# Initial values and wait thresholds of eight hand-over semaphores shared by the Scalar, Vector and Tensor engines

A Trainium2 kernel in raw Bass, reviewed for correctness before it was run.

## The reference

~~~python
import math
import jax, jax.numpy as jnp
from jax import lax
import numpy as np
D_MODEL = 2048
BATCH = 1
SEQ = 256
DEPTH = 1
CHUNK = 64
EPS = 1e-6
M_HEADS = 8
M_HEAD_DIM = D_MODEL // M_HEADS
M_WIDTH = M_HEADS * M_HEAD_DIM
M_CONV = 4
A_HEADS = 8
A_QK_DIM = D_MODEL // (2 * A_HEADS * 2) * 2
A_V_DIM = 2 * A_QK_DIM
A_QK_WIDTH = A_HEADS * 2 * A_QK_DIM
A_WIDTH = A_HEADS * A_V_DIM
Q_BLOCK = 128
ALIBI_SLOPES = 2.0 ** (-8.0 * np.arange(1, A_HEADS + 1) / A_HEADS)
D_FF = 5632
FF_CONV = 3
IN_SIZES = (2 * M_WIDTH,
            M_WIDTH,
            M_WIDTH,
            2 * M_HEADS,
            A_QK_WIDTH,
            A_QK_WIDTH,
            A_WIDTH,
            2 * D_MODEL)
IN_TOTAL = int(sum(IN_SIZES))
IN_SPLITS = [int(s) for s in np.cumsum(IN_SIZES)[:-1]]
kernel_name = 'hybrid_mlstm_diffattn_convffn'
def rmsnorm(x, g):
    xf = x.astype(jnp.float32)
    y = xf * lax.rsqrt(jnp.mean(xf * xf, axis=-1, keepdims=True) + EPS)
    return (y * g.astype(jnp.float32)).astype(x.dtype)
def head_rmsnorm(x, g):
    H, Dh = x.shape[2], x.shape[3]
    return rmsnorm(x, g.reshape(H, Dh))
def causal_dwconv(x, w, b):
    K, C = w.shape
    y = lax.conv_general_dilated(x, w[:, None, :].astype(x.dtype), window_strides=(1,),
                                 padding=[(K - 1, 0)], dimension_numbers=('NWC', 'WIO', 'NWC'),
                                 feature_group_count=C)
    return y + b.astype(x.dtype)
def mlstm_chunkwise(q, k, v, i_pre, logf):
    B, S, H, Dk = q.shape
    Dv = v.shape[-1]
    N = S // CHUNK
    f32 = jnp.float32
    def to_chunks(t):
        t = t.astype(f32).reshape((B, N, CHUNK, H) + t.shape[3:])
        return jnp.moveaxis(t, (1, 3), (0, 2))
    tri = jnp.tril(jnp.ones((CHUNK, CHUNK), bool))
    def step(carry, inp):
        C, n, m = carry
        qc, kc, vc, ic, fc = inp
        b = jnp.cumsum(fc, axis=-1)
        a = b + m[..., None]
        dmat = b[..., :, None] - b[..., None, :] + ic[..., None, :]
        dmat = jnp.where(tri, dmat, -jnp.inf)
        m_t = jnp.maximum(a, jnp.max(dmat, axis=-1))
        w_ts = jnp.exp(dmat - m_t[..., None])
        w_inter = jnp.exp(a - m_t)
        s_qk = jnp.einsum('bhtd,bhsd->bhts', qc, kc) * w_ts
        num = (jnp.einsum('bhts,bhsv->bhtv', s_qk, vc)
               + w_inter[..., None] * jnp.einsum('bhtk,bhkv->bhtv', qc, C))
        den = jnp.sum(s_qk, axis=-1) + w_inter * jnp.einsum('bhtk,bhk->bht', qc, n)
        h = num / jnp.maximum(jnp.abs(den), jnp.exp(-m_t))[..., None]
        b_last = b[..., -1]
        logw_s = b_last[..., None] - b + ic
        m_new = jnp.maximum(b_last + m, jnp.max(logw_s, axis=-1))
        ws = jnp.exp(logw_s - m_new[..., None])
        decay = jnp.exp(b_last + m - m_new)
        kw = kc * ws[..., None]
        C_new = decay[..., None, None] * C + jnp.einsum('bhsk,bhsv->bhkv', kw, vc)
        n_new = decay[..., None] * n + jnp.sum(kw, axis=2)
        return (C_new, n_new, m_new), h
    init = (jnp.zeros((B, H, Dk, Dv), f32), jnp.zeros((B, H, Dk), f32), jnp.zeros((B, H), f32))
    xs = (to_chunks(q) * (Dk ** -0.5), to_chunks(k), to_chunks(v), to_chunks(i_pre), to_chunks(logf))
    _, h = lax.scan(step, init, xs)
    return jnp.moveaxis(h, (0, 2), (1, 3)).reshape(B, S, H, Dv)
def diff_attention(q, k, v, lam):
    B, S, H, _, Dk = q.shape
    scale = Dk ** -0.5
    slopes = jnp.asarray(ALIBI_SLOPES, jnp.float32)
    lam = lam.astype(jnp.float32)
    outs = []
    for j in range(S // Q_BLOCK):
        start, end = j * Q_BLOCK, (j + 1) * Q_BLOCK
        qpos = jnp.arange(start, end)
        kpos = jnp.arange(end)
        s = jnp.einsum('bqhcd,bshcd->bhcqs', q[:, start:end], k[:, :end]).astype(jnp.float32) * scale
        dist = jnp.abs(qpos[:, None] - kpos[None, :]).astype(jnp.float32)
        allowed = (kpos[None, :] // CHUNK) <= (qpos[:, None] // CHUNK)
        s = jnp.where(allowed, s - slopes[:, None, None, None] * dist, -1e30)
        p = jax.nn.softmax(s, axis=-1)
        attn = p[:, :, 0] - lam * p[:, :, 1]
        outs.append(jnp.einsum('bhqs,bshd->bqhd', attn.astype(v.dtype), v[:, :end]))
    return jnp.concatenate(outs, axis=1)
def setup_inputs(seed: int = 0) -> dict:
    key = jax.random.key(seed)
    ks = jax.random.split(key, 24)
    f32 = jnp.float32
    def nrm(k, shape, scale):
        return jax.random.normal(k, shape, f32) * scale
    def gain(k, n):
        return 1.0 + nrm(k, (DEPTH, n), 0.02)
    b_i = nrm(ks[3], (DEPTH, M_HEADS), 0.1)
    b_f = jnp.linspace(3.0, 6.0, M_HEADS, dtype=f32)[None, :] + nrm(ks[4], (DEPTH, M_HEADS), 0.1)
    return {
        'x': nrm(ks[0], (BATCH, SEQ, D_MODEL), 1.0),
        'g_pre_mix': gain(ks[1], D_MODEL),
        'w_in': nrm(ks[2], (DEPTH, D_MODEL, IN_TOTAL), D_MODEL ** -0.5),
        'b_gates': jnp.concatenate([b_i, b_f], axis=-1),
        'm_conv_w': nrm(ks[5], (DEPTH, M_CONV, 2 * M_WIDTH), M_CONV ** -0.5),
        'm_conv_b': nrm(ks[6], (DEPTH, 2 * M_WIDTH), 0.02),
        'm_head_norm': gain(ks[7], M_WIDTH),
        'lambda_q1': nrm(ks[8], (DEPTH, A_QK_DIM), 0.1),
        'lambda_k1': nrm(ks[9], (DEPTH, A_QK_DIM), 0.1),
        'lambda_q2': nrm(ks[10], (DEPTH, A_QK_DIM), 0.1),
        'lambda_k2': nrm(ks[11], (DEPTH, A_QK_DIM), 0.1),
        'a_head_norm': gain(ks[12], A_WIDTH),
        'w_branch_m': nrm(ks[13], (DEPTH, M_WIDTH, D_MODEL), M_WIDTH ** -0.5),
        'w_branch_a': nrm(ks[14], (DEPTH, A_WIDTH, D_MODEL), A_WIDTH ** -0.5),
        'w_out': nrm(ks[15], (DEPTH, D_MODEL, D_MODEL), D_MODEL ** -0.5),
        'g_post_mix': gain(ks[16], D_MODEL),
        'g_pre_ffn': gain(ks[17], D_MODEL),
        'w_up': nrm(ks[18], (DEPTH, D_MODEL, 2 * D_FF), D_MODEL ** -0.5),
        'ffn_conv_w': nrm(ks[19], (DEPTH, FF_CONV, 2 * D_FF), FF_CONV ** -0.5),
        'ffn_conv_b': nrm(ks[20], (DEPTH, 2 * D_FF), 0.02),
        'w_down': nrm(ks[21], (DEPTH, D_FF, D_MODEL), D_FF ** -0.5),
        'g_post_ffn': gain(ks[22], D_MODEL),
    }
def reference(x, g_pre_mix, w_in, b_gates, m_conv_w, m_conv_b, m_head_norm,
              lambda_q1, lambda_k1, lambda_q2, lambda_k2, a_head_norm,
              w_branch_m, w_branch_a, w_out, g_post_mix, g_pre_ffn,
              w_up, ffn_conv_w, ffn_conv_b, w_down, g_post_ffn):
    B, S, _ = x.shape
    for l in range(DEPTH):
        lam_init = 0.8 - 0.6 * math.exp(-0.3 * l)
        h = rmsnorm(x, g_pre_mix[l])
        proj = h @ w_in[l]
        m_qk, m_v, m_o, m_if, a_q, a_k, a_v, merge = jnp.split(proj, IN_SPLITS, axis=-1)
        m_qk = jax.nn.silu(causal_dwconv(m_qk, m_conv_w[l], m_conv_b[l]))
        m_q, m_k = jnp.split(m_qk, 2, axis=-1)
        m_if = m_if.astype(jnp.float32) + b_gates[l].astype(jnp.float32)
        i_pre, f_pre = jnp.split(m_if, 2, axis=-1)
        hm = mlstm_chunkwise(m_q.reshape(B, S, M_HEADS, M_HEAD_DIM),
                             m_k.reshape(B, S, M_HEADS, M_HEAD_DIM),
                             m_v.reshape(B, S, M_HEADS, M_HEAD_DIM),
                             i_pre, jax.nn.log_sigmoid(f_pre))
        hm = head_rmsnorm(hm, m_head_norm[l]).reshape(B, S, M_WIDTH).astype(x.dtype)
        y_m = (jax.nn.sigmoid(m_o) * hm) @ w_branch_m[l]
        lam = (jnp.exp(jnp.dot(lambda_q1[l].astype(jnp.float32), lambda_k1[l].astype(jnp.float32)))
               - jnp.exp(jnp.dot(lambda_q2[l].astype(jnp.float32), lambda_k2[l].astype(jnp.float32)))
               + lam_init)
        ha = diff_attention(a_q.reshape(B, S, A_HEADS, 2, A_QK_DIM),
                            a_k.reshape(B, S, A_HEADS, 2, A_QK_DIM),
                            a_v.reshape(B, S, A_HEADS, A_V_DIM), lam)
        ha = head_rmsnorm(ha, a_head_norm[l]) * (1.0 - lam_init)
        y_a = ha.reshape(B, S, A_WIDTH) @ w_branch_a[l]
        g_m, g_a = jnp.split(jax.nn.sigmoid(merge), 2, axis=-1)
        mix = (g_m * y_m + g_a * y_a) @ w_out[l]
        x = x + rmsnorm(mix, g_post_mix[l])
        h = rmsnorm(x, g_pre_ffn[l])
        u = causal_dwconv(h @ w_up[l], ffn_conv_w[l], ffn_conv_b[l])
        gate, val = jnp.split(u, 2, axis=-1)
        y = (jax.nn.gelu(gate, approximate=True) * val) @ w_down[l]
        x = x + rmsnorm(y, g_post_ffn[l])
    return x
_drawn_inputs = setup_inputs
def setup_inputs(seed=0):
    import zlib
    import numpy as np
    out = dict(_drawn_inputs(seed))
    spreads = {}
    factors = {'m_conv_b': 8.0,
     'm_head_norm': 6.09,
     'a_head_norm': 4.23,
     'g_post_mix': 3.504,
     'g_pre_ffn': 3.415,
     'ffn_conv_b': 3.428,
     'g_post_ffn': 4.887}
    for name, (base, spread) in spreads.items():
        noise = np.random.default_rng([zlib.crc32(name.encode()), seed]).standard_normal(out[name].shape)
        drawn = base * np.exp(spread * noise) if base else spread * noise
        out[name] = __import__('jax').numpy.asarray(drawn.astype(out[name].dtype))
    for name, factor in factors.items():
        out[name] = (out[name] * factor).astype(out[name].dtype)
    return out
~~~

## The kernel before

This version passed the check below.

Parts that the change does not touch are left out, as marked.

~~~python
from contextlib import ExitStack
import numpy as np
import concourse.bass as bass
from concourse import mybir
F32 = mybir.dt.float32
F32R = mybir.dt.float32r
ALU = mybir.AluOpType
ACT = mybir.ActivationFunctionType
AX_X = mybir.AxisListType.X
ds = bass.ds
P = 128
T = 256
TB = T // P
D = 2048
KT = D // P
HEADS = 8
HD = D // HEADS
QKD = 128
DFF = 5632
FT = DFF // P
CHUNK = 64
EPS = 1e-6
LAM_INIT = 0.2
SCALE_A = float(QKD) ** -0.5
M_Q, M_K, M_V, M_O = 0, D, 2 * D, 3 * D
M_IF = 4 * D
A_Q = M_IF + 2 * HEADS
A_K, A_V, G_M, G_A = A_Q + D, A_Q + 2 * D, A_Q + 3 * D, A_Q + 4 * D
RING = 4
UNIT = 1024
LOOKAHEAD = 3
UNITS_CHUNK = KT // 2
TURNS_MIX, U_MIX = 4, 8 * UNITS_CHUNK
TURNS_BR, U_BR = 4, 3 * UNITS_CHUNK
TURNS_OUT, U_OUT = KT // 4, 8
TURNS_UP, U_UP = DFF // 512, 2 * UNITS_CHUNK
TURNS_DOWN, U_DOWN = FT // 4, 8
BASE_MIX = 0
BASE_BR = BASE_MIX + TURNS_MIX * U_MIX
BASE_OUT = BASE_BR + TURNS_BR * U_BR
BASE_UP = BASE_OUT + TURNS_OUT * U_OUT
BASE_DOWN = BASE_UP + TURNS_UP * U_UP
UNITS = BASE_DOWN + TURNS_DOWN * U_DOWN
C_MCW, C_MCB = 0, 128
C_GPM, C_GMH, C_GAH, C_GPF = 160, 176, 192, 208
C_FCW, C_FCB = 224, 488
C_ALL = 576
X_MS, S_MS = 0, 4
S_ID, S_ALIBI, S_TRI, S_SLOPE, S_ALL = 0, 128, 512, 640, 648
# ... lines 50 to 61 left out
def build_layer(nc, x, g_pre_mix, w_in, b_gates, m_conv_w, m_conv_b, m_head_norm, lambda_q1, lambda_k1,
# ... lines 63 to 68 left out
    gates_dram = nc.dram_tensor("gates_dram", [T, 2 * HEADS], F32, kind="Internal").ap()
    rows_dram = nc.dram_tensor("rows_dram", [3, HEADS, T], F32, kind="Internal").ap()
    ctx = ExitStack()
    with ctx:
        def sb(name, shape, dt=F32, stack=ctx):
            return stack.enter_context(nc.sbuf_tensor(name, shape, dt))
        def sem(name):
            return ctx.enter_context(nc.semaphore(name))
# ... lines 77 to 130 left out
        ps = ctx.enter_context(nc.psum_tensor("ps", [P, 8, 512], F32))
# ... lines 132 to 193 left out
        m_onT = sem("m_onT")
        m_gated = sem("m_gated")
        m_hi = sem("m_hi")
        m_done = sem("m_done")
        ga_read = sem("ga_read")
        bm_read = sem("bm_read")
        ba_read = sem("ba_read")
        y_ready = sem("y_ready")
        ks_h = sem("ks_h")
        ks_done = sem("ks_done")
# ... lines 204 to 212 left out
        gate_tanh = sem("gate_tanh")
        gate_read = sem("gate_read")
        val_read = sem("val_read")
        act_ready = sem("act_ready")
        fin_ready = sem("fin_ready")
        stored = sem("stored")
# ... lines 219 to 224 left out
        def _(sp):
# ... lines 226 to 232 left out
            for b in range(TB):
                sp.dma_start(gm[:].rearrange("p (b k) t -> p b (k t)", b=TB)[:, b, :], x_v[:, b, :]).then_inc(x_loaded[b], 16)
            with sp.Fori(1, TURNS_MIX + 1) as turn:
                for c, base in enumerate((A_Q, A_K, A_V, M_Q, M_K, M_V, M_O, G_M)):
                    for i in range(UNITS_CHUNK):
                        u = c * UNITS_CHUNK + i
                        load(turn * U_MIX + (u - U_MIX), u % RING, chunk_unit(u, w_in_v, turn * 512 + (base - 512)))
            with sp.Fori(1, TURNS_BR + 1) as turn:
                for c, (view, base) in enumerate(((w_in_v, G_A), (w_bm_v, 0), (w_ba_v, 0))):
                    for i in range(UNITS_CHUNK):
                        u = c * UNITS_CHUNK + i
                        load(turn * U_BR + (BASE_BR - U_BR + u), u % RING, chunk_unit(u, view, turn * 512 + (base - 512)))
            with sp.Fori(1, TURNS_OUT + 1) as turn:
                for u in range(U_OUT):
                    half = u % 2 * UNIT
                    load(turn * U_OUT + (BASE_OUT - U_OUT + u), u % RING,
                         (raw[:, u % RING:u % RING + 1, :], w_out_v[:, ds(turn * 4 + (u // 2 - 4), 1), half:half + UNIT]))
            with sp.Fori(1, TURNS_UP + 1) as turn:
                for u in range(U_UP):
                    col = turn * 512 + ((DFF if u >= UNITS_CHUNK else 0) - 512)
                    load(turn * U_UP + (BASE_UP - U_UP + u), u % RING, chunk_unit(u, w_up_v, col))
            with sp.Fori(1, TURNS_DOWN + 1) as turn:
# ... lines 255 to 263 left out
        def _(pool):
# ... lines 265 to 283 left out
            PADS = 128
# ... lines 285 to 325 left out
            with nc.allow_non_contiguous_dma("gates by token, a few thousand elements"):
                for which in range(2):
                    for b in range(TB):
                        pool.dma_start(um[:, which, b, :], rows_dram[1 + which][:, b * P:(b + 1) * P].rearrange("h p -> p h")
                                       ).then_inc(gates_ready, 16)
                        pool.wait_ge(gates_ready, 32 + 16 * (2 * which + b))
            with pool.Fori(0, TURNS_MIX) as g:
                pool.wait_ge(a_ss, g + 1)
                root(ss[:, 4:8], ss[:, 0:4], 1).then_inc(a_rs, 1)
# ... lines 335 to 352 left out
        def _(scalar):
# ... lines 354 to 362 left out
            def banks(lo, n, k):
                return ps[:, lo:lo + n, :].rearrange("p b (t c) -> p (b t) c", c=k)
            def norm_tiles(count, gain):
                for k in range(KT):
                    if k % 2 == 0:
                        scalar.wait_ge(h_psum, (count + k) // 2 + 1)
                    ins = copy(h_hi[:, k, :], ps[:, tile_bank(k), k % 2 * T:k % 2 * T + T],
                               scale=chan[:, gain + k:gain + k + 1])
                    if k % 2:
                        ins.then_inc(h_hi_done, 1)
            def mean_square(b, src, junk, column, done):
                nc.scalar.activation(junk, src, ACT.Square, scale=float(D) ** -0.5,
                                     accum_out=stat[:, column + b:column + b + 1]).then_inc(done, 1)
            nc.scalar.sem_inc(read_act, 2)
            scalar.dma_start(shp[:], consts).then_inc(shp_loaded, 16)
            stage = prob[:].rearrange("p a b -> p (a b)").rearrange("p (k c) -> p k c", c=P)
            for row, (k, vec) in ((0, (1, m_conv_b)), (32, (1, g_pre_mix)), (48, (1, m_head_norm)), (64, (1, a_head_norm)),
                                  (80, (1, g_pre_ffn)), (0, (5, ffn_conv_b))):
                n = vec.shape[1] // P
                scalar.dma_start(stage[row:row + n, k, :], vec[0].rearrange("(r c) -> r c", c=P)).then_inc(rows_loaded, 16)
            scalar.dma_start(stage[:, 0, :], m_conv_w[0].rearrange("j (r c) -> (j r) c", c=P)).then_inc(rows_loaded, 16)
            for j in range(3):
                scalar.dma_start(stage[0:88, 2 + j, :], ffn_conv_w[0][j].rearrange("(r c) -> r c", c=P)).then_inc(rows_loaded, 16)
            wif_raw = v[:, 0, 0:KT * 2 * HEADS].rearrange("p (k c) -> p k c", c=2 * HEADS)
            scalar.dma_start(wif_raw, w_in_v[:, :, M_IF:M_IF + 2 * HEADS]).then_inc(wif_loaded, 16)
            scalar.dma_start(gbias[:], b_gates[0].partition_broadcast(P)).then_inc(lam_loaded, 16)
            lams = on[:].rearrange("p a b c -> p (a b c)")
            for i, vec in enumerate((lambda_q1, lambda_q2, lambda_k1, lambda_k2)):
                scalar.dma_start(lams[:, i * QKD:(i + 1) * QKD], vec[0].partition_broadcast(P)).then_inc(lam_loaded, 16)
# ... lines 392 to 412 left out
            def conv_terms(g, c, pair, dst, tiles):
                for t in tiles:
                    tile = g * 4 + (t + (KT if c == 4 else 0))
                    nc_in = ps[:, 2 * pair + t // 2, t % 2 * T:t % 2 * T + T]
                    ins = nc.scalar.activation(dst[:, t, :], nc_in, ACT.Identity, bias=chan[:, ds(tile + C_MCB, 1)],
                                               scale=chan[:, ds(tile + (C_MCW + 96), 1)])
                ins.then_inc(conv_bias, 1)
            with scalar.Fori(0, TURNS_MIX) as g:
                for u in range(U_MIX):
# ... lines 422 to 458 left out
                    if u in (31, 32, 39, 40):
                        c = 3 if u < 35 else 4
                        dst = qT if c == 3 else kT
                        t0 = 0 if u % 8 == 7 else 2
                        if t0 == 0:
                            scalar.wait_ge(pe_done, g * U_MIX + units_done(u))
                        conv_terms(g, c, c % 2, dst, (t0, t0 + 1))
                    if u in (33, 41):
                        dst = qT if u == 33 else kT
                        scalar.wait_ge(conv_sum, g * 4 + (2 if u == 33 else 4))
                        nc.scalar.activation(prob[:].rearrange("p a b -> p (a b)")[:, 0:4 * T],
                                             dst[:].rearrange("p t c -> p (t c)"), ACT.Tanh, scale=0.5).then_inc(conv_tanh, 1)
# ... lines 471 to 478 left out
                        scalar.wait_ge(pe_done, g * U_MIX + units_done(u))
                        copy(v[:], banks(2, 2, 512)).then_inc(read_act, 1)
                    if u == 50:
                        scalar.wait_ge(m_num, g + 1)
                        for j in range(2):
                            for b in range(TB):
                                ins = nc.scalar.activation(on[:, b, j, :], ps[:, 6 + j, b * HD:b * HD + HD], ACT.Square,
                                                           scale=float(HD) ** -0.5, accum_out=ss[:, 8 + 2 * j + b:9 + 2 * j + b])
                        nc.scalar.activation(floor2[:], um[:, 1, :, ds(g * 2, 2)].rearrange("p b j -> p j b"), ACT.Exp,
                                             scale=-2.0).then_inc(m_ss, 1)
                    if u == 55:
                        scalar.wait_ge(pe_done, g * U_MIX + units_done(u))
                        nc.scalar.activation(og[:], banks(0, 2, T), ACT.Tanh, scale=0.5).then_inc(read_act, 1)
                    if u == 56:
                        scalar.wait_ge(m_gated, g + 1)
                        tmp = prob[:].rearrange("p a b -> p (a b)")[:, 0:4 * T].rearrange("p (t c) -> p t c", c=T)
                        for t in range(4):
                            ins = nc.scalar.activation(hm_hi[:, ds(g * 4 + t, 1), :], tmp[:, t:t + 1, :], ACT.Copy,
                                                       scale=chan[:, ds(g * 4 + (C_GMH + t), 1)])
                        ins.then_inc(m_hi, 1)
                    if u == 63:
                        scalar.wait_ge(pe_done, g * U_MIX + units_done(u))
                        nc.scalar.activation(gm[:, ds(g * 4, 4), :], banks(2, 2, T), ACT.Tanh, scale=0.5).then_inc(read_act, 1)
            with scalar.Fori(0, TURNS_BR) as g:
                for u in range(U_BR):
                    split_ahead(g, U_BR, BASE_BR, u)
                    if u == 7:
                        scalar.wait_ge(pe_done, g * U_BR + units_done(BASE_BR + u))
                        scalar.wait_ge(y_ready, g)
                        nc.scalar.activation(ga[:], banks(4, 2, T), ACT.Tanh, scale=0.5).then_inc(ga_read, 1)
            def rows_phase(turns, per_turn, base, src, scale, last_phase):
                for k in range(2):
                    copy(ks_hi[:, k:k + 1, :], src[:, k:k + 1, :], scale=scale).then_inc(ks_h, 1)
                def turn(g, last):
                    for u in range(per_turn):
                        if not (last and last_phase and u + LOOKAHEAD >= per_turn):
                            split_ahead(g, per_turn, base, u)
                        k = u // 2 + 2
                        if u % 2 == 0 and not (last and k >= 4):
                            copy(ks_hi[:, k % RING:k % RING + 1, :], src[:, ds(g * 4 + k, 1), :], scale=scale).then_inc(ks_h, 1)
                with scalar.Fori(0, turns - 1) as g:
                    turn(g, False)
                turn(turns - 1, True)
            scalar.wait_ge(y_ready, TURNS_BR)
            scalar.dma_start(x1[:], x_v).then_inc(xres_loaded, 16)
            scalar.dma_start(gpost[:], g_post_mix[0].partition_broadcast(P)).then_inc(gpost_loaded, 16)
            rows_phase(TURNS_OUT, U_OUT, BASE_OUT, y, 0.5, False)
            for b in range(TB):
                scalar.wait_ge(pe_done, units_done(BASE_UP - 1))
                mean_square(b, ps[:, 4 * b:4 * b + 4, :].rearrange("p b c -> p (b c)"), xn[:, b, :], S_MS, mix_ms)
            for b in range(TB):
                scalar.wait_ge(x1_ready, b + 1)
                mean_square(b, x1[:, b, :], xn[:, b, :], X_MS, x_ms)
            norm_tiles(KT, C_GPF)
            def up_terms(g, first_tile, pair, dst):
                for t in range(4):
                    tile = g * 4 + (first_tile + t)
                    ins = nc.scalar.activation(dst[:, t, :], ps[:, 2 * pair + t // 2, t % 2 * T:t % 2 * T + T], ACT.Identity,
                                               bias=chan[:, ds(tile + C_FCB, 1)], scale=chan[:, ds(tile + (C_FCW + 176), 1)])
                ins.then_inc(up_bias, 1)
            with scalar.Fori(0, TURNS_UP) as g:
                for u in range(U_UP):
                    split_ahead(g, U_UP, BASE_UP, u)
                    if u == 7:
                        scalar.wait_ge(pe_done, g * U_UP + units_done(BASE_UP + u))
                        scalar.wait_ge(act_ready, g)
                        up_terms(g, 0, 0, gate)
                    if u == 8:
                        scalar.wait_ge(gate_read, g + 1)
                        nc.scalar.activation(poly[:, 0:4, :], gate[:, 0:4, :], ACT.Square).then_inc(gate_sq, 1)
                    if u == 10:
                        scalar.wait_ge(gate_arg, g + 1)
                        nc.scalar.activation(poly[:, 0:4, :], poly[:, 0:4, :], ACT.Tanh,
                                             scale=(2.0 / np.pi) ** 0.5).then_inc(gate_tanh, 1)
                    if u == 15:
                        scalar.wait_ge(pe_done, g * U_UP + units_done(BASE_UP + u))
                        up_terms(g, FT, 1, gate[:, 4:8, :])
            scalar.wait_ge(act_ready, TURNS_UP)
            scalar.dma_start(gpost[:], g_post_ffn[0].partition_broadcast(P)).then_inc(gpost_loaded, 16)
            rows_phase(TURNS_DOWN, U_DOWN, BASE_DOWN, act, 1.0, True)
            for b in range(TB):
                scalar.wait_ge(pe_done, units_done(UNITS - 1))
                mean_square(b, ps[:, 4 * b:4 * b + 4, :].rearrange("p b c -> p (b c)"), xn[:, b, :], S_MS, mix_ms)
        @block.vector
        def _(vec):
            def stt(out_ap, in0, scalar, in1, op0, op1):
                return nc.vector.scalar_tensor_tensor(out=out_ap, in0=in0, scalar=scalar, in1=in1, op0=op0, op1=op1)
            def split(n, slot):
                vec.wait_ge(hi_done, n + 1)
                nc.vector.tensor_tensor(w_lo[:, slot, :], raw[:, slot, :], w_hi[:, slot, :].bitcast(F32),
                                        ALU.subtract).then_inc(lo_done, 1)
            def split_ahead(turn, per_turn, base, u):
                u += LOOKAHEAD
                split(turn * per_turn + (base + u), u % RING)
            def norm_tiles(count, gain):
                for k in range(KT):
                    if k % 2 == 0:
                        vec.wait_ge(h_hi_done, (count + k) // 2 + 1)
                    stt(h_lo[:, k, :], ps[:, tile_bank(k), k % 2 * T:k % 2 * T + T], chan[:, gain + k:gain + k + 1],
                        h_hi[:, k, :].bitcast(F32), ALU.mult, ALU.subtract).then_inc(h_done, 1)
            nc.vector.sem_inc(raw_free, RING)
            vec.wait_ge(chan_raw, 1)
            nc.vector.tensor_scalar(chan[:, C_GMH:C_GMH + KT], chan[:, C_GMH:C_GMH + KT], 0.5, None, ALU.mult)
            nc.vector.tensor_scalar(chan[:, C_GAH:C_GAH + KT], chan[:, C_GAH:C_GAH + KT], 1.0 - LAM_INIT, None,
                                    ALU.mult).then_inc(chan_ready, 1)
            xin = gm[:].rearrange("p (b k) t -> p b (k t)", b=TB)
            for b in range(TB):
                vec.wait_ge(x_rs, b + 1)
                nc.vector.tensor_scalar(xin[:, b, :], xin[:, b, :], stat[:, X_MS + 2 + b:X_MS + 3 + b], None,
                                        ALU.mult).then_inc(xn_ready, 1)
            vec.wait_ge(wif_h, 1)
            wif_raw = v[:, 0, 0:KT * 2 * HEADS].rearrange("p (k c) -> p k c", c=2 * HEADS)
            nc.vector.tensor_tensor(wif_lo[:], wif_raw, wif_hi[:].bitcast(F32), ALU.subtract).then_inc(wif_ready, 1)
            for u in range(LOOKAHEAD):
                split(u, u)
            norm_tiles(0, C_GPM)
            vec.wait_ge(lam_loaded, 16 * 5)
            vec.wait_ge(gates_psum, 1)
            nc.vector.tensor_tensor(gts[:], ps[:, 7, 0:4 * HEADS].rearrange("p (b c) -> p b c", b=TB),
                                    gbias[:].unsqueeze(1).broadcast_to([P, TB, 2 * HEADS]), ALU.add).then_inc(gates_sb, 1)
            lams = on[:].rearrange("p a b c -> p (a b c)")
            nc.vector.tensor_tensor(lams[:, 512:768], lams[:, 0:256], lams[:, 256:512], ALU.mult)
            vec.drain()
            nc.vector.reduce_sum(lam[:, 0:2], lams[:, 512:768].rearrange("p (a c) -> p a c", a=2), AX_X).then_inc(lam_dots, 1)
            vec.wait_ge(gates_exp, 1)
            nc.vector.tensor_scalar(gtmp[:], gtmp[:], 1.0, None, ALU.add).then_inc(gates_abs, 1)
            vec.wait_ge(lam_exp, 1)
            stt(lam[:, 2:3], lam[:, 1:2], -LAM_INIT, lam[:, 0:1], ALU.add, ALU.subtract)
# ... lines 607 to 610 left out
            def conv_taps(g, c, pair, dst, tiles, taps, first_tile, weight, stride):
# ... lines 612 to 619 left out
                return ins
            with vec.Fori(0, TURNS_MIX) as g:
                for u in range(U_MIX):
                    split_ahead(g, U_MIX, BASE_MIX, u)
                    if u in (18, 19):
# ... lines 625 to 628 left out
                        vec.drain()
                        nc.vector.reduce_max(mx[:, j, 0, :], prob[:, 2 * j:2 * j + 2, 0:128], AX_X)
                        nc.vector.reduce_max(mx[:, j, 1, :], prob[:, 2 * j:2 * j + 2, 128:384], AX_X)
                        vec.drain()
                        nc.vector.tensor_scalar(mx[:, j, :, :], mx[:, j, :, :], -SCALE_A, None, ALU.mult).then_inc(a_max, 1)
                    if u in (20, 21):
                        j = u - 20
                        vec.wait_ge(a_exp, g * 2 + (j + 1))
                        nc.vector.reciprocal(sm[:, j, :, :], sm[:, j, :, :])
                        vec.drain()
                        nc.vector.tensor_scalar(sm[:, j, :, 1:2], sm[:, j, :, 1:2], lam[:, 2:3], None, ALU.mult)
                        for blk, (c0, c1) in enumerate(((0, 128), (128, 384))):
                            nc.vector.tensor_scalar(prob[:, 2 * j, c0:c1], prob[:, 2 * j, c0:c1], sm[:, j, blk, 0:1], None, ALU.mult)
                        vec.drain()
                        for blk, (c0, c1) in enumerate(((0, 128), (128, 384))):
# ... lines 644 to 646 left out
                    if u == 26:
                        vec.wait_ge(a_rs, g + 1)
                        for j in range(2):
                            for b in range(TB):
                                ins = nc.vector.tensor_scalar(on[:, b, j, :], ps[:, 6 + j, b * HD:b * HD + HD],
                                                              ss[:, 4 + 2 * j + b:5 + 2 * j + b], None, ALU.mult)
                        ins.then_inc(a_on, 1)
# ... lines 654 to 660 left out
                    if u in (31, 32, 39, 40):
                        c = 3 if u < 35 else 4
                        t0 = 0 if u % 8 == 7 else 2
                        vec.wait_ge(conv_bias, g * 4 + ((c - 3) * 2 + t0 // 2 + 1))
                        ins = conv_taps(g, c, c % 2, qT if c == 3 else kT, (t0, t0 + 1), 4, (c - 3) * KT, C_MCW, 32)
                        ins.then_inc(conv_sum, 1)
                        if t0 == 2:
                            vec.drain().then_inc(read_dve, 1)
                    if u in (34, 42):
                        dst = (qT if u == 34 else kT)[:].rearrange("p t c -> p (t c)")
                        vec.wait_ge(conv_tanh, g * 2 + (1 if u == 34 else 2))
                        stt(dst, flat[:, 0:4 * T], 1.0, dst, ALU.add, ALU.mult).then_inc(qk_ready, 1)
                    if u == 42:
                        vec.drain()
                        vec.wait_ge(gates_ready, 80)
                        for j in range(2):
                            row = neg_g[:, ds(g * 2 + j, 1), :]
                            w3 = prob[:, j, :].rearrange("p (b c) -> p b c", c=P)
                            nc.vector.tensor_tensor(w3[:, 0:3:2, :], row.rearrange("p a (b c) -> p (a b) c", c=P), tri, ALU.add)
                            ins = nc.vector.tensor_copy(prob[:, j:j + 1, P:2 * P], row[:, :, P:2 * P])
                        ins.then_inc(m_arg, 1)
                    if u == 44:
# ... lines 683 to 688 left out
                    if u == 50:
                        vec.wait_ge(m_num, g + 1)
                        nc.vector.tensor_copy(den2[:], ps[:, 4:6, 384:386])
                        vec.drain()
                        nc.vector.tensor_tensor(den2[:], den2[:], den2[:], ALU.mult)
                        vec.drain()
                        vec.wait_ge(m_ss, g + 1)
                        nc.vector.tensor_tensor(den2[:], den2[:], floor2[:], ALU.max).then_inc(m_d2, 1)
                    if u == 51:
                        vec.wait_ge(m_rs, g + 1)
                        for j in range(2):
                            for b in range(TB):
                                ins = nc.vector.tensor_scalar(on[:, b, j, :], ps[:, 6 + j, b * HD:b * HD + HD],
                                                              ss[:, 12 + 2 * j + b:13 + 2 * j + b], None, ALU.mult)
                        ins.then_inc(m_on, 1)
                    if u == 56:
                        vec.wait_ge(m_onT, g + 1)
                        vec.wait_ge(read_act, g * 6 + 7)
                        stt(flat[:, 0:4 * T].rearrange("p (a b) -> p a b", a=2), og[:].rearrange("p (a t) c -> p a (t c)", a=2),
                            1.0, ps[:, 4:6, :], ALU.add, ALU.mult).then_inc(m_gated, 1)
                    if u == 57:
                        vec.wait_ge(m_hi, g + 1)
# ... lines 711 to 713 left out
                                      hm_hi[:, ds(g * 4 + t, 1), :].bitcast(F32), ALU.mult, ALU.subtract)
                        ins.then_inc(m_done, 1)
            def halves(ap):
                return ap.rearrange("p (a t) c -> p a (t c)", a=2)
            with vec.Fori(0, TURNS_BR) as g:
                for u in range(U_BR):
                    split_ahead(g, U_BR, BASE_BR, u)
                    if u == 15:
                        vec.wait_ge(pe_done, g * U_BR + units_done(BASE_BR + u))
                        vec.wait_ge(read_act, 6 * TURNS_MIX + 2)
                        stt(halves(y[:, ds(g * 4, 4), :]), halves(gm[:, ds(g * 4, 4), :]), 1.0, ps[:, 0:2, :],
                            ALU.add, ALU.mult).then_inc(bm_read, 1)
                    if u == 23:
                        vec.wait_ge(pe_done, g * U_BR + units_done(BASE_BR + u))
                        vec.wait_ge(ga_read, g + 1)
                        stt(halves(y_tmp[:]), halves(ga[:]), 1.0, ps[:, 2:4, :], ALU.add, ALU.mult).then_inc(ba_read, 1)
                        vec.drain()
                        nc.vector.tensor_tensor(y[:, ds(g * 4, 4), :], y[:, ds(g * 4, 4), :], y_tmp[:], ALU.add).then_inc(y_ready, 1)
            def rows_phase(turns, per_turn, base, src, scale, last_phase, tiles_before):
                def lo(k, slot, count):
                    vec.wait_ge(ks_h, count)
                    stt(ks_lo[:, slot:slot + 1, :], src[:, k, :], scale, ks_hi[:, slot:slot + 1, :].bitcast(F32),
                        ALU.mult, ALU.subtract).then_inc(ks_done, 1)
                for k in range(2):
                    lo(slice(k, k + 1), k, tiles_before + k + 1)
                def turn(g, last):
                    for u in range(per_turn):
                        if not (last and last_phase and u + LOOKAHEAD >= per_turn):
                            split_ahead(g, per_turn, base, u)
# ... lines 743 to 749 left out
            def residual(b, count, dst, done):
# ... lines 751 to 753 left out
                vec.drain()
                nc.vector.tensor_tensor(dst[:, b, :], x1[:, b, :], xn[:, b, :], ALU.add).then_inc(done, 1)
            vec.wait_ge(gpost_loaded, 16)
            vec.wait_ge(xres_loaded, 16)
            for b in range(TB):
                residual(b, 0, x1, x1_ready)
            for b in range(TB):
                vec.wait_ge(x_rs, TB + b + 1)
                nc.vector.tensor_scalar(xn[:, b, :], x1[:, b, :], stat[:, X_MS + 2 + b:X_MS + 3 + b], None,
                                        ALU.mult).then_inc(xn_ready, 1)
            norm_tiles(KT, C_GPF)
            with vec.Fori(0, TURNS_UP) as g:
                for u in range(U_UP):
                    split_ahead(g, U_UP, BASE_UP, u)
                    if u == 7:
                        vec.wait_ge(up_bias, g * 2 + 1)
                        conv_taps(g, 0, 0, gate, range(4), 3, 0, C_FCW, 88).then_inc(gate_read, 1)
                    if u == 9:
                        vec.wait_ge(gate_sq, g + 1)
                        nc.vector.tensor_scalar(poly[:, 0:4, :], poly[:, 0:4, :], 0.044715, 1.0, ALU.mult, ALU.add)
                        vec.drain()
                        nc.vector.tensor_tensor(poly[:, 0:4, :], poly[:, 0:4, :], gate[:, 0:4, :], ALU.mult).then_inc(gate_arg, 1)
                    if u == 11:
                        vec.wait_ge(gate_tanh, g + 1)
                        stt(gate[:, 0:4, :], poly[:, 0:4, :], 1.0, gate[:, 0:4, :], ALU.add, ALU.mult)
                    if u == 15:
                        vec.wait_ge(up_bias, g * 2 + 2)
                        conv_taps(g, 1, 1, gate[:, 4:8, :], range(4), 3, FT, C_FCW, 88).then_inc(val_read, 1)
                        vec.drain()
                        stt(act[:, ds(g * 4, 4), :], gate[:, 0:4, :], 0.5, gate[:, 4:8, :], ALU.mult, ALU.mult).then_inc(act_ready, 1)
            rows_phase(TURNS_DOWN, U_DOWN, BASE_DOWN, act, 1.0, True, KT)
            vec.wait_ge(gpost_loaded, 32)
# ... lines 786 to 788 left out
        def _(pe):
# ... lines 790 to 830 left out
            def heads_out():
# ... lines 832 to 835 left out
                return last
            nc.tensor.sem_inc(pe_done, RING)
            stage = prob[:].rearrange("p a b -> p (a b)").rearrange("p (k c) -> p k c", c=P)
            pe.wait_ge(shp_loaded, 16)
# ... lines 840 to 852 left out
            with pe.Fori(0, TURNS_MIX) as g:
                for u in range(U_MIX):
                    c = u // UNITS_CHUNK
                    if u % UNITS_CHUNK == 0:
                        if c in (5, 6):
                            pe.wait_ge(read_dve, g * 2 + (c - 4))
                        else:
                            pe.wait_ge(read_act, g * 6 + (c + 1 if c < 5 else 6))
                    ready(g * U_MIX + (BASE_MIX + u))
                    if c in (2, 5):
                        unit_tokens(u, c % 2)
                    else:
                        unit_channels(u, c % 2, h_hi, h_lo)
                    if u == 17:
                        pe.wait_ge(read_act, g * 6 + 4)
                        pe.wait_ge(m_gated, g)
                        pe.wait_ge(gates_sb, 1)
                        for j in range(2):
                            for m in range(2):
                                q, k = qT[:, 2 * j + m, :], kT[:, 2 * j + m, :]
                                bank = 4 + 2 * j + m
                                nc.tensor.matmul(ps[:, bank, 0:P], q[:, 0:P], k[:, 0:P], start=True, stop=True)
                                last = nc.tensor.matmul(ps[:, bank, P:P + T], q[:, P:T], k[:, 0:T], start=True, stop=True)
                            last.then_inc(a_score, 1)
                    if u == 22:
                        pe.wait_ge(a_prob, g * 2 + 2)
                        for j in range(2):
                            for b in range(3):
                                last = nc.tensor.transpose(ps[:, 4 + j, b * P:(b + 1) * P], prob[:, 2 * j, b * P:(b + 1) * P], ident)
                        last.then_inc(a_probT, 1)
# ... lines 883 to 904 left out
                        for j in range(2):
                            head_values(prob[:, 2 + j, :], j)
                            for b, parts in ((0, (0,)), (1, (1, 2))):
                                for i, part in enumerate(parts):
                                    last = nc.tensor.matmul(ps[:, 4 + j, 384 + b:385 + b], prob[:, 2 + j, part * P:(part + 1) * P],
                                                            ones[:], start=i == 0, stop=i == len(parts) - 1)
                        last.then_inc(m_num, 1)
                    if u == 54:
                        pe.wait_ge(m_on, g + 1)
                        heads_out().then_inc(m_onT, 1)
            with pe.Fori(0, TURNS_BR) as g:
                for u in range(U_BR):
                    c = u // UNITS_CHUNK
                    if u == 0:
                        pe.wait_ge(ga_read, g)
                        pe.wait_ge(m_gated, TURNS_MIX)
                    if u == 8:
                        pe.wait_ge(bm_read, g)
                        pe.wait_ge(read_act, 6 * TURNS_MIX + 1)
                        pe.wait_ge(m_done, TURNS_MIX)
                    if u == 16:
                        pe.wait_ge(ba_read, g)
                        pe.wait_ge(read_act, 6 * TURNS_MIX + 2)
                        pe.wait_ge(a_done, TURNS_MIX)
                    ready(g * U_BR + (BASE_BR + u))
                    unit_channels(u, (2, 0, 1)[c], *((h_hi, h_lo), (hm_hi, hm_lo), (ha_hi, ha_lo))[c])
            def rows_phase(turns, per_turn, base, tiles_before, bank_waits):
                def turn(g, first, last):
                    for u in range(per_turn):
                        if first and u < 2:
                            bank_waits(u)
                        if u % 2 == 0:
                            pe.wait_ge(ks_done, g * 4 + (tiles_before + u // 2 + 1))
                        ready(g * per_turn + (base + u))
                        slot, kslot = u % RING, u // 2 % RING
                        for b in range(TB):
# ... lines 941 to 943 left out
                                    o = ps[:, 4 * b + u % 2 * 2 + n, :]
                                    ins = nc.tensor.matmul(o, act_part, w_hi[:, slot, n * 512:n * 512 + 512],
                                                           start=first and u < 2 and part == 0,
                                                           stop=last and u >= per_turn - 2 and part == 1, skip_group_check=True)
                                    if part == 0:
                                        ins = nc.tensor.matmul(o, act_part, w_lo[:, slot, n * 512:n * 512 + 512],
                                                               start=False, stop=False, skip_group_check=True)
                        ins.then_inc(pe_done, 1)
                turn(0, True, False)
                with pe.Fori(1, turns - 1) as g:
                    turn(g, False, False)
                turn(turns - 1, False, True)
            def out_banks(u):
                if u == 0:
                    pe.wait_ge(ga_read, TURNS_BR)
                    pe.wait_ge(bm_read, TURNS_BR)
                    pe.wait_ge(m_on, TURNS_MIX)
                else:
                    pe.wait_ge(ba_read, TURNS_BR)
            rows_phase(TURNS_OUT, U_OUT, BASE_OUT, 0, out_banks)
            transposes(xn, KT)
            with pe.Fori(0, TURNS_UP) as g:
                for u in range(U_UP):
                    if u == 0:
                        pe.wait_ge(gate_read, g)
                    if u == 8:
                        pe.wait_ge(val_read, g)
                    if u < UNITS_CHUNK:
                        pe.wait_ge(h_done, KT + 2 * u + 2)
                    ready(g * U_UP + (BASE_UP + u))
                    unit_channels(u, u // UNITS_CHUNK, h_hi, h_lo)
            def down_banks(u):
                pe.wait_ge(gate_read if u == 0 else val_read, TURNS_UP)
            rows_phase(TURNS_DOWN, U_DOWN, BASE_DOWN, KT, down_banks)
_INS = ['x', 'g_pre_mix', 'w_in', 'b_gates', 'm_conv_w', 'm_conv_b', 'm_head_norm', 'lambda_q1', 'lambda_k1',
        'lambda_q2', 'lambda_k2', 'a_head_norm', 'w_branch_m', 'w_branch_a', 'w_out', 'g_post_mix', 'g_pre_ffn',
        'w_up', 'ffn_conv_w', 'ffn_conv_b', 'w_down', 'g_post_ffn']
def kernel(**inputs):
    import concourse.bacc as bacc
    from concourse.bass_utils import run_bass_kernel_spmd
    nc = bacc.Bacc("TRN2", target_bir_lowering=False, num_devices=1)
    arrays, args = {}, []
    for name in _INS:
        a = np.ascontiguousarray(inputs[name])
        arrays[f"in_{name}"] = a
        args.append(nc.dram_tensor(f"in_{name}", a.shape, mybir.dt.from_np(a.dtype), kind="ExternalInput").ap())
    arrays["shape_constants"] = shape_constants()
    args.append(nc.dram_tensor("shape_constants", (P, S_ALL), F32, kind="ExternalInput").ap())
    args.append(nc.dram_tensor("out", (1, T, D), F32, kind="ExternalOutput").ap())
# ... lines 993 to 996 left out
~~~

## The change

Eight semaphores that signal a consumed or finished buffer (`m_gated`, `y_ready`, `bm_read`, `ba_read`, `gate_read`, `val_read`, `act_ready`, `ga_read`) now start at one instead of zero. Each is raised once at the head of the engine that also raises it later, as `read_act`, `pe_done` and `raw_free` already are. Every wait on them moves up by one, so first-trip waits that asked for zero now ask for one. Compute, buffers and data order stay as they were.

~~~diff
--- before.py
+++ after.py
@@ -373,8 +373,9 @@
             def mean_square(b, src, junk, column, done):
                 nc.scalar.activation(junk, src, ACT.Square, scale=float(D) ** -0.5,
                                      accum_out=stat[:, column + b:column + b + 1]).then_inc(done, 1)
             nc.scalar.sem_inc(read_act, 2)
+            nc.scalar.sem_inc(ga_read, 1)
             scalar.dma_start(shp[:], consts).then_inc(shp_loaded, 16)
             stage = prob[:].rearrange("p a b -> p (a b)").rearrange("p (k c) -> p k c", c=P)
             for row, (k, vec) in ((0, (1, m_conv_b)), (32, (1, g_pre_mix)), (48, (1, m_head_norm)), (64, (1, a_head_norm)),
                                   (80, (1, g_pre_ffn)), (0, (5, ffn_conv_b))):
@@ -489,9 +490,9 @@
                     if u == 55:
                         scalar.wait_ge(pe_done, g * U_MIX + units_done(u))
                         nc.scalar.activation(og[:], banks(0, 2, T), ACT.Tanh, scale=0.5).then_inc(read_act, 1)
                     if u == 56:
-                        scalar.wait_ge(m_gated, g + 1)
+                        scalar.wait_ge(m_gated, g + 2)
                         tmp = prob[:].rearrange("p a b -> p (a b)")[:, 0:4 * T].rearrange("p (t c) -> p t c", c=T)
                         for t in range(4):
                             ins = nc.scalar.activation(hm_hi[:, ds(g * 4 + t, 1), :], tmp[:, t:t + 1, :], ACT.Copy,
                                                        scale=chan[:, ds(g * 4 + (C_GMH + t), 1)])
@@ -503,9 +504,9 @@
                 for u in range(U_BR):
                     split_ahead(g, U_BR, BASE_BR, u)
                     if u == 7:
                         scalar.wait_ge(pe_done, g * U_BR + units_done(BASE_BR + u))
-                        scalar.wait_ge(y_ready, g)
+                        scalar.wait_ge(y_ready, g + 1)
                         nc.scalar.activation(ga[:], banks(4, 2, T), ACT.Tanh, scale=0.5).then_inc(ga_read, 1)
             def rows_phase(turns, per_turn, base, src, scale, last_phase):
                 for k in range(2):
                     copy(ks_hi[:, k:k + 1, :], src[:, k:k + 1, :], scale=scale).then_inc(ks_h, 1)
@@ -518,9 +519,9 @@
                             copy(ks_hi[:, k % RING:k % RING + 1, :], src[:, ds(g * 4 + k, 1), :], scale=scale).then_inc(ks_h, 1)
                 with scalar.Fori(0, turns - 1) as g:
                     turn(g, False)
                 turn(turns - 1, True)
-            scalar.wait_ge(y_ready, TURNS_BR)
+            scalar.wait_ge(y_ready, TURNS_BR + 1)
             scalar.dma_start(x1[:], x_v).then_inc(xres_loaded, 16)
             scalar.dma_start(gpost[:], g_post_mix[0].partition_broadcast(P)).then_inc(gpost_loaded, 16)
             rows_phase(TURNS_OUT, U_OUT, BASE_OUT, y, 0.5, False)
             for b in range(TB):
@@ -540,21 +541,21 @@
                 for u in range(U_UP):
                     split_ahead(g, U_UP, BASE_UP, u)
                     if u == 7:
                         scalar.wait_ge(pe_done, g * U_UP + units_done(BASE_UP + u))
-                        scalar.wait_ge(act_ready, g)
+                        scalar.wait_ge(act_ready, g + 1)
                         up_terms(g, 0, 0, gate)
                     if u == 8:
-                        scalar.wait_ge(gate_read, g + 1)
+                        scalar.wait_ge(gate_read, g + 2)
                         nc.scalar.activation(poly[:, 0:4, :], gate[:, 0:4, :], ACT.Square).then_inc(gate_sq, 1)
                     if u == 10:
                         scalar.wait_ge(gate_arg, g + 1)
                         nc.scalar.activation(poly[:, 0:4, :], poly[:, 0:4, :], ACT.Tanh,
                                              scale=(2.0 / np.pi) ** 0.5).then_inc(gate_tanh, 1)
                     if u == 15:
                         scalar.wait_ge(pe_done, g * U_UP + units_done(BASE_UP + u))
                         up_terms(g, FT, 1, gate[:, 4:8, :])
-            scalar.wait_ge(act_ready, TURNS_UP)
+            scalar.wait_ge(act_ready, TURNS_UP + 1)
             scalar.dma_start(gpost[:], g_post_ffn[0].partition_broadcast(P)).then_inc(gpost_loaded, 16)
             rows_phase(TURNS_DOWN, U_DOWN, BASE_DOWN, act, 1.0, True)
             for b in range(TB):
                 scalar.wait_ge(pe_done, units_done(UNITS - 1))
@@ -576,8 +577,10 @@
                         vec.wait_ge(h_hi_done, (count + k) // 2 + 1)
                     stt(h_lo[:, k, :], ps[:, tile_bank(k), k % 2 * T:k % 2 * T + T], chan[:, gain + k:gain + k + 1],
                         h_hi[:, k, :].bitcast(F32), ALU.mult, ALU.subtract).then_inc(h_done, 1)
             nc.vector.sem_inc(raw_free, RING)
+            for starts_at_one in (m_gated, y_ready, bm_read, ba_read, gate_read, val_read, act_ready):
+                nc.vector.sem_inc(starts_at_one, 1)
             vec.wait_ge(chan_raw, 1)
             nc.vector.tensor_scalar(chan[:, C_GMH:C_GMH + KT], chan[:, C_GMH:C_GMH + KT], 0.5, None, ALU.mult)
             nc.vector.tensor_scalar(chan[:, C_GAH:C_GAH + KT], chan[:, C_GAH:C_GAH + KT], 1.0 - LAM_INIT, None,
                                     ALU.mult).then_inc(chan_ready, 1)
@@ -724,9 +727,9 @@
                         stt(halves(y[:, ds(g * 4, 4), :]), halves(gm[:, ds(g * 4, 4), :]), 1.0, ps[:, 0:2, :],
                             ALU.add, ALU.mult).then_inc(bm_read, 1)
                     if u == 23:
                         vec.wait_ge(pe_done, g * U_BR + units_done(BASE_BR + u))
-                        vec.wait_ge(ga_read, g + 1)
+                        vec.wait_ge(ga_read, g + 2)
                         stt(halves(y_tmp[:]), halves(ga[:]), 1.0, ps[:, 2:4, :], ALU.add, ALU.mult).then_inc(ba_read, 1)
                         vec.drain()
                         nc.vector.tensor_tensor(y[:, ds(g * 4, 4), :], y[:, ds(g * 4, 4), :], y_tmp[:], ALU.add).then_inc(y_ready, 1)
             def rows_phase(turns, per_turn, base, src, scale, last_phase, tiles_before):
@@ -864,9 +867,9 @@
                     else:
                         unit_channels(u, c % 2, h_hi, h_lo)
                     if u == 17:
                         pe.wait_ge(read_act, g * 6 + 4)
-                        pe.wait_ge(m_gated, g)
+                        pe.wait_ge(m_gated, g + 1)
                         pe.wait_ge(gates_sb, 1)
                         for j in range(2):
                             for m in range(2):
                                 q, k = qT[:, 2 * j + m, :], kT[:, 2 * j + m, :]
@@ -915,16 +918,16 @@
             with pe.Fori(0, TURNS_BR) as g:
                 for u in range(U_BR):
                     c = u // UNITS_CHUNK
                     if u == 0:
-                        pe.wait_ge(ga_read, g)
-                        pe.wait_ge(m_gated, TURNS_MIX)
+                        pe.wait_ge(ga_read, g + 1)
+                        pe.wait_ge(m_gated, TURNS_MIX + 1)
                     if u == 8:
-                        pe.wait_ge(bm_read, g)
+                        pe.wait_ge(bm_read, g + 1)
                         pe.wait_ge(read_act, 6 * TURNS_MIX + 1)
                         pe.wait_ge(m_done, TURNS_MIX)
                     if u == 16:
-                        pe.wait_ge(ba_read, g)
+                        pe.wait_ge(ba_read, g + 1)
                         pe.wait_ge(read_act, 6 * TURNS_MIX + 2)
                         pe.wait_ge(a_done, TURNS_MIX)
                     ready(g * U_BR + (BASE_BR + u))
                     unit_channels(u, (2, 0, 1)[c], *((h_hi, h_lo), (hm_hi, hm_lo), (ha_hi, ha_lo))[c])
@@ -954,27 +957,27 @@
                     turn(g, False, False)
                 turn(turns - 1, False, True)
             def out_banks(u):
                 if u == 0:
-                    pe.wait_ge(ga_read, TURNS_BR)
-                    pe.wait_ge(bm_read, TURNS_BR)
+                    pe.wait_ge(ga_read, TURNS_BR + 1)
+                    pe.wait_ge(bm_read, TURNS_BR + 1)
                     pe.wait_ge(m_on, TURNS_MIX)
                 else:
-                    pe.wait_ge(ba_read, TURNS_BR)
+                    pe.wait_ge(ba_read, TURNS_BR + 1)
             rows_phase(TURNS_OUT, U_OUT, BASE_OUT, 0, out_banks)
             transposes(xn, KT)
             with pe.Fori(0, TURNS_UP) as g:
                 for u in range(U_UP):
                     if u == 0:
-                        pe.wait_ge(gate_read, g)
+                        pe.wait_ge(gate_read, g + 1)
                     if u == 8:
-                        pe.wait_ge(val_read, g)
+                        pe.wait_ge(val_read, g + 1)
                     if u < UNITS_CHUNK:
                         pe.wait_ge(h_done, KT + 2 * u + 2)
                     ready(g * U_UP + (BASE_UP + u))
                     unit_channels(u, u // UNITS_CHUNK, h_hi, h_lo)
             def down_banks(u):
-                pe.wait_ge(gate_read if u == 0 else val_read, TURNS_UP)
+                pe.wait_ge(gate_read if u == 0 else val_read, TURNS_UP + 1)
             rows_phase(TURNS_DOWN, U_DOWN, BASE_DOWN, KT, down_banks)
 _INS = ['x', 'g_pre_mix', 'w_in', 'b_gates', 'm_conv_w', 'm_conv_b', 'm_head_norm', 'lambda_q1', 'lambda_k1',
         'lambda_q2', 'lambda_k2', 'a_head_norm', 'w_branch_m', 'w_branch_a', 'w_out', 'g_post_mix', 'g_pre_ffn',
         'w_up', 'ffn_conv_w', 'ffn_conv_b', 'w_down', 'g_post_ffn']
~~~

## The check

The check is the build for the chip, then a run in the instruction-level simulator with its race detector on. The run must end, and the outputs must be finite and agree with the reference within bounds. The ways it can end:

A. it passes
B. a data race: two accesses to the same memory (SBUF, PSUM or DRAM) that nothing orders, a PSUM bank conflict among them
C. a semaphore race: a wait that different increments can meet, or an increment or clear that is not ordered with a wait and can change what the wait sees
D. deadlock or hang: instructions wait on each other for ever, whether the build finds the cycle, the simulator stops, or the run times out
E. NaN or inf turns up in an output or on the way
F. wrong values: finite, but they differ from the reference by more than the check allows
G. a read of memory that was never written or still holds another tile's data, or an access out of bounds
H. the build refuses the kernel: no space, an operand or instruction that the hardware rules do not allow, or a check of the builder such as low-precision accumulation
I. the chip stops the program with an error

## The review, before the run

The change adds no compute and moves no buffer. The risks are a wait left unshifted, a threshold above the total, an initial increment that comes too late, and an increment unordered with later ones.

**Totals against highest waits.** TURNS_MIX = 4, TURNS_BR = 4, TURNS_UP = 5632/512 = 11.
- `m_gated`: 1 + 4 = 5. The Scalar engine waits `g + 2`, at most 5. PE at u == 17 waits `g + 1`, at most 4, then `TURNS_MIX + 1` = 5.
- `ga_read`: 1 + 4 = 5. Vector waits `g + 2`, at most 5. PE waits `g + 1`, then `TURNS_BR + 1` = 5.
- `y_ready`: 5. Scalar waits `g + 1`, at most 4, then 5.
- `bm_read` and `ba_read`: 5 each. PE waits `g + 1`, then 5 in `out_banks`.
- `gate_read`: 1 + 11 = 12. Scalar waits `g + 2`, at most 12. PE waits `g + 1`, then `TURNS_UP + 1` = 12 in `down_banks`.
- `val_read`: 12. PE waits `g + 1`, then 12.
- `act_ready`: 12. Scalar waits `g + 1`, then 12.

No threshold exceeds its total. Each wait names the same data increment as before: old threshold n is now n + 1 with one free count.

**Missed waits.** A wait left at its old value would be one trip too weak, which would race on a PSUM bank or on `gate`, `og` or `ga`. Every shown wait on the eight names is shifted, including the conditional `gate_read if u == 0 else val_read`. Waits on neighbours (`m_on`, `m_hi`, `m_done`, `gate_sq`, `gate_arg`, `gate_tanh`, `up_bias`) are rightly untouched, because those semaphores did not change.

**Who raises them.** `ga_read` is raised only by the Scalar activation into `ga[:]`, and its initial count comes from `nc.scalar.sem_inc(ga_read, 1)`. The other seven are raised only by Vector instructions, and their initial counts come from the Vector loop over `starts_at_one`. Each semaphore keeps a single raising engine. The initial increment precedes every later one in program order, and no earlier engine instruction could still be completing. No wait can be met by two competing increments. `read_act` and `pe_done` use the same pattern in the version that passed.

**Hang at the start.** The Vector increments follow `sem_inc(raw_free, RING)` and precede `vec.wait_ge(chan_raw, 1)`. The Scalar one precedes its first DMA. Even if they were delayed until `chan_raw`, the first PE wait on one of them is u == 17 of the first mix trip, after the setup. Nothing in the shown setup waits on any of the eight, so no cycle forms.

**Reuse, recounted on trip g.**
- PE overwrites banks 4 to 7 at u == 17 after `m_gated` reaches g + 1, which is g finished gatings.
- Scalar reads `tmp` only after `g + 2`, which includes this trip's gating.
- `y_tmp` is formed after `ga_read` reaches `g + 2`, which includes this trip's tanh.
- `ga` is overwritten after `y_ready` reaches `g + 1`, so all g earlier sums are complete.
- `poly` squares `gate` after `gate_read` reaches `g + 2`, this trip's taps.
- `gate` is rewritten after `act_ready` reaches `g + 1`.

**Build.** `g + 2` is another register-plus-constant threshold, simpler than `g * U_MIX + ...` elsewhere. `sem_inc` with an immediate is already in use. No semaphore is added. `starts_at_one` is a fresh local name, and the shown code never rebinds the semaphore names.

**Numerics, shapes, initialisation.** Untouched.

The place that deserves the least trust is the omitted code in the PE and Scalar mix loops. An unshifted `m_gated` wait there would weaken the order by a trip. The shown waits already close every reuse these semaphores guard, so this is unlikely.

Chances: A 91%, B 2%, C 3%, D 2%, E 0.3%, F 0.7%, G 0.3%, H 0.5%, I 0.2%.

Forecast: A.

## The result

The version passed the check.

## Which parts matter

Each of these was run through the same check:

- the change without its part at lines 544 to 580 (from `scalar.wait_ge(act_ready, g)`) of the kernel before: deadlocked ("DeadlockException: Deadlock detected! / simulate(): machine quiescent with 7 timeline(s) still parked — deadlock: /   core 0 I-1184: parked on SemWait { wait: SyncWait { sync_type: semaphore, id: 150, ant_name: Some("a_ss"), wait_mode: sem_ge_reg, wait_value: None, wait_reg: Some("Pool_tmp_1181") }, receive_overhead_ns: 35 }")
- the change without its part at lines 919 to 926 (from `pe.wait_ge(ga_read, g)`) of the kernel before: passed the check
- the change without its part at lines 958 to 976 (from `pe.wait_ge(ga_read, TURNS_BR)`) of the kernel before: passed the check

## Why

The pass rests on a uniform shift. Each of the eight semaphores gets one free count, and every shown wait on it asks for one more, so each wait still needs the same number of data increments.

**Totals.** With TURNS_MIX = TURNS_BR = 4 and TURNS_UP = 11, `m_gated`, `ga_read`, `y_ready`, `bm_read` and `ba_read` end at 5. `gate_read`, `val_read` and `act_ready` end at 12. The highest waits are `g + 2` on the last trip and the `+ 1` waits after the loops. They ask for exactly 5 and 12.

**Vector's free counts are needed as a set.** In the run without the part at lines 544 to 580, the `starts_at_one` loop is gone. The two Scalar `act_ready` waits and the Scalar `gate_read` wait also return to their old values. The waits in the other parts stay shifted, and the run deadlocked.

- PE reaches u == 17 on trip 0 and asks `pe.wait_ge(m_gated, g + 1)`, that is 1.
- The only shown data increment of `m_gated` is Vector's at u == 56, behind `vec.wait_ge(m_onT, g + 1)`.
- PE raises `m_onT` at u == 54, later in its own order than u == 17.
- So PE waits for Vector, and Vector can only get there after PE.

The printed timeline is another one: Pool, parked on `a_ss`. The increment of `a_ss` is not printed above and the other six timelines are not listed. The PE wait is therefore read from the code, though it fits.

**The free counts disturb no order.** `ga_read` is raised in the shown code only by Scalar, and the other seven only by Vector. Each initial `sem_inc` stands at the head of the same engine, so no two engines compete to meet a wait. The increments announce no earlier work. The Trainium skill, "PSUM — Partial Sum Buffer", warns that an increment on a sequencer-only instruction does not prove earlier engine work complete. Nothing here relies on that.

**Not every shift is needed for the order.** Two runs left PE waits at their old values, one count too weak, and passed. One covered the four waits of the branch loop. The other covered `out_banks`, the up loop and `down_banks`. The likely cause is the weight ring.

- PE's unit 0 of a branch trip needs weights that Scalar and Vector split at u = 21 of the trip before, with LOOKAHEAD = 3 and U_BR = 24. That is after the tanh at u == 7. The `m_gated` wait of the first branch trip is covered likewise: Vector's split at u = 61 of the last mix trip follows its gating at u == 56.
- PE's unit 8 needs Vector's split at u = 5 of the same trip, after `bm_read` at u == 15 of the trip before. Unit 16 needs the split at u = 13, after `ba_read` at u == 23 of the trip before.
- In the up loop, units 0 and 8 need the splits at u = 13 of the trip before and u = 5 of the same trip. Both follow the matching taps.
- Row-phase unit 1 is split one step before the last `ba_read` or `val_read`. There `ks_done`, awaited at u == 0, covers it, because Vector raises it after the loop.

This assumes that `ready`, whose body is left out, waits for the split weights.

**Where a slip would probably hurt.** At Scalar u == 56, `m_gated` at `g + 1` would let Scalar read `tmp` before this trip's gating. At Scalar u == 8, `gate_read` at `g + 1` would let `ACT.Square` read `gate` before this trip's taps. No other shown wait orders either pair. Neither slip was run on its own.

The evidence does not settle which other single shifts are needed. The deadlocked run also says nothing about the three Scalar waits it restored, since by the count above it stops before reaching them.

## On a chip

No run on a chip is shown. The Trainium skill, "PSUM — Partial Sum Buffer", says that engines meeting in one bank and quadrant raise `PSUM_COLLISION` and can return wrong data, so the claim that these waits keep PE and the readers apart under real timing rests on the code and the simulator alone.

## The review in hindsight

The forecast was right. The deciding step was the count "No threshold exceeds its total", together with the check that each initial increment sits on the engine that raises the semaphore later. The first run with a part left out agrees with the count: with Vector's increments gone and all but three of the waits still shifted, the kernel deadlocks.

One claim was too strong: "A wait left at its old value would be one trip too weak, which would race on a PSUM bank or on `gate`, `og` or `ga`." Two runs with PE waits left at their old values passed. The review treated each wait as the only order between writer and reader. It did not set LOOKAHEAD = 3 against the trip lengths, which puts the weight split for PE's next use after the read in the splitting engine's program order. It also did not use `ks_done` for the row phases. The same lines would have separated waits that other signals probably cover from waits such as the two Scalar ones on `m_gated` and `gate_read` that nothing else shown replaces.

## What to carry to other kernels

When a semaphore is given a nonzero start, recount its total and every wait together: here the kernel deadlocked when Vector's seven initial increments were left out while all but three of the waits stayed shifted. Where one engine alone raises the semaphore, put the initial increment at the head of that engine, so that no second engine raises it. A pass does not show that each wait was shifted correctly, because two sets of waits left one count too weak also passed; ask for each wait whether another signal already orders the same pair.
